# A change to a kernel

A Trainium2 kernel in Tile. Each change is traced through the code before it is run; then its result is given, and at the end why.

## The inputs

From the reference program:

~~~python
D_MODEL = 1024
BATCH = 1
SEQ = 1024
DEPTH = 1
DEC_BATCH = 8
DEC_SEQ = 8
PAST_LEN = 1024
PAGE_SIZE = 128
N_META = 16
ATTN_HEADS = 4
HEAD_DIM = 64
V_DIM = 2 * HEAD_DIM
ATTN_WIDTH = ATTN_HEADS * V_DIM
CONV_WIDTH = D_MODEL - ATTN_WIDTH
QK_COLS = ATTN_HEADS * 2 * HEAD_DIM
IN_COLS = 2 * QK_COLS + ATTN_WIDTH + 3 * CONV_WIDTH
CONV_K = 3
D_FF = 2816
Q_BLOCK = 128
RMS_EPS = 1e-6
SUBLN_EPS = 1e-5
NEG_INF = -1e30
kernel_name = "hymba_diffattn_shortconv_macaron_step"
_drawn_inputs = setup_inputs
def setup_inputs(seed: int = 0) -> dict:
    key = jax.random.key(seed)
    ks = jax.random.split(key, 32)
    n_pages = PAST_LEN // PAGE_SIZE
    n_used = DEC_BATCH * n_pages
    n_pool = n_used + n_used // 4
    f32 = jnp.float32
    def nrm(k, shape, scale):
        return jax.random.normal(k, shape, f32) * scale
    def gain(k):
        return 1.0 + nrm(k, (DEPTH, D_MODEL), 0.05)
    page_table = jax.random.permutation(ks[0], n_pool)[:n_used].reshape(DEC_BATCH, n_pages).astype(jnp.int32)
    return {
        "x_prompt": nrm(ks[1], (BATCH, SEQ, D_MODEL), 1.0),
        "x_sample": nrm(ks[2], (DEC_BATCH, DEC_SEQ, D_MODEL), 1.0),
        "cache_k": nrm(ks[3], (DEPTH, n_pool, PAGE_SIZE, ATTN_HEADS, 2, HEAD_DIM), 1.0),
        "cache_v": nrm(ks[4], (DEPTH, n_pool, PAGE_SIZE, ATTN_HEADS, V_DIM), 1.0),
        "state_conv": nrm(ks[5], (DEPTH, DEC_BATCH, CONV_K - 1, CONV_WIDTH), 1.0),
        "page_table": page_table,
        "meta_tokens": nrm(ks[6], (N_META, D_MODEL), 1.0),
        "ffn1_pre_g": gain(ks[7]),
        "ffn1_w_gate": nrm(ks[8], (DEPTH, D_MODEL, D_FF), D_MODEL ** -0.5),
        "ffn1_w_up": nrm(ks[9], (DEPTH, D_MODEL, D_FF), D_MODEL ** -0.5),
        "ffn1_w_down": nrm(ks[10], (DEPTH, D_FF, D_MODEL), D_FF ** -0.5),
        "ffn1_post_g": gain(ks[11]),
        "mix_pre_g": gain(ks[12]),
        "w_in": nrm(ks[13], (DEPTH, D_MODEL, IN_COLS), D_MODEL ** -0.5),
        "lambda_q1": nrm(ks[14], (DEPTH, HEAD_DIM), 0.1),
        "lambda_k1": nrm(ks[15], (DEPTH, HEAD_DIM), 0.1),
        "lambda_q2": nrm(ks[16], (DEPTH, HEAD_DIM), 0.1),
        "lambda_k2": nrm(ks[17], (DEPTH, HEAD_DIM), 0.1),
        "subln_g": 1.0 + nrm(ks[18], (DEPTH, V_DIM), 0.05),
        "conv_w": nrm(ks[19], (DEPTH, CONV_K, CONV_WIDTH), CONV_K ** -0.5),
        "w_out": nrm(ks[20], (DEPTH, D_MODEL, D_MODEL), D_MODEL ** -0.5),
        "mix_post_g": gain(ks[21]),
        "ffn2_pre_g": gain(ks[22]),
        "ffn2_w_gate": nrm(ks[23], (DEPTH, D_MODEL, D_FF), D_MODEL ** -0.5),
        "ffn2_w_up": nrm(ks[24], (DEPTH, D_MODEL, D_FF), D_MODEL ** -0.5),
        "ffn2_w_down": nrm(ks[25], (DEPTH, D_FF, D_MODEL), D_FF ** -0.5),
        "ffn2_post_g": gain(ks[26]),
    }
def setup_inputs(seed=0):
    import zlib
    import numpy as np
    out = dict(_drawn_inputs(seed))
    spreads = {}
    factors = {'lambda_q1': 8.0, 'subln_g': 2.692, 'ffn2_post_g': 3.556}
    for name, (base, spread) in spreads.items():
        noise = np.random.default_rng([zlib.crc32(name.encode()), seed]).standard_normal(out[name].shape)
        drawn = base * np.exp(spread * noise) if base else spread * noise
        out[name] = __import__('jax').numpy.asarray(drawn.astype(out[name].dtype))
    for name, factor in factors.items():
        out[name] = (out[name] * factor).astype(out[name].dtype)
    return out
~~~

## The kernel

This version passes the check below. Parts that the changes do not touch are left out, as marked.

~~~python
import math
from contextlib import ExitStack, nullcontext
import concourse.bass as bass
import concourse.tile as tile
from concourse import mybir
from concourse._compat import with_exitstack
F32 = mybir.dt.float32
F32R = mybir.dt.float32r
I32 = mybir.dt.int32
AF = mybir.ActivationFunctionType
ALU = mybir.AluOpType
AX = mybir.AxisListType
P = 128
D = 1024
C = D // P
N_META, SEQ = 16, 1024
TP = N_META + SEQ
DB, DT = 8, 8
TS = DB * DT
T = TP + TS
G = 276
HT = 2 * G
H, DH, DV = 4, 64, 128
FF = 2816
NF = FF // P
BLOCKS = (3, 5, 5, 5, 4)
PAGE, NPG = 128, 8
LAMBDA_INIT = 0.8 - 0.6 * math.exp(-0.0)
RMS_EPS, SUBLN_EPS = 1e-6, 1e-5
NQ = 512
PAIRS = [(0, 1), (4, 5), (2, 3), (6, 7), (8, 9), (10, 11),
         (16, 20), (17, 21), (12, 13), (18, 22), (19, 23), (14, 15)]
K_ID, K_MASK, K_MNEW, K_E, K_SEL, K_SGN = 0, 128, 640, 960, 1024, 1088
K_W = 1090
@with_exitstack
def hybrid_step(ctx: ExitStack, tc: tile.TileContext, ins, outs, n_pool):
    nc = tc.nc
    pool = lambda name, bufs, space=None: ctx.enter_context(
        tc.tile_pool(name=name, bufs=bufs, **({"space": space} if space else {})))
# ... lines 40 to 45 left out
    def nm(s):
        uid[0] += 1
        return f"{s}_{uid[0]}"
    f32 = lambda ap: ap.bitcast(F32)
    def enter_psum(**banks):
        entered = []
        for tag, n in banks.items():
            guard = tc.tile_pool(name=f"ps_{tag}", bufs=1, space=bass.MemoryType.PSUM, reuse_waits="tile")
            entered.append((tag, n, guard, guard.__enter__()))
        return [g for _, _, g, _ in entered], {tag: (p, n) for tag, n, _, p in entered}
    def leave(guards):
        for g in guards[::-1]:
            g.__exit__(None, None, None)
    FFN_BANKS = {"mm": 6, "st": 2}
    MIX_BANKS = {"qk": 3, "fl": 1, "po": 2, "sa": 2}
    ps_guard, psum = enter_psum(**FFN_BANKS)
    def bank(tag):
        p, n = psum[tag]
        return p.tile([P, 512], F32, tag=tag, name=nm(tag), bufs=n)
    W = mem.tile([P, 7168], F32R, name="W")
    WR = mem.tile([P, 2560], F32, name="WR")
    wset = W.rearrange("p (j h n) -> p j h n", j=7, h=2)
    wraw = WR[:, :2048].rearrange("p (q n) -> p q n", q=4)
    lay = {}
    def enter_layout():
        guard = tc.tile_pool(name="layout", bufs=1, reuse_waits="tile")
        m = guard.__enter__()
        X = [m.tile([P, 15456], F32R, tag=f"X{p}", name=nm("X")) for p in range(2)]
        Y = [m.tile([P, C * HT], F32, tag=f"Y{p}", name=nm("Y")) for p in range(2)]
        lay.update(guard=guard, pool=m, X=X, Y=Y,
                   x14=[x.rearrange("p (j k t) -> p j k t", j=14, k=4) for x in X],
                   xs=[x.rearrange("p (s h t) -> p s h t", s=14, h=2) for x in X],
                   yv=[y.rearrange("p (c t) -> p c t", c=C) for y in Y],
                   R=[m.tile([P, HT], F32, tag=f"R{p}", name=nm("R")) for p in range(2)])
    enter_layout()
    def res_of(p, c):
        s0 = (8 * (c // 4) + c % 4) * G
        return f32(lay["X"][p][:, s0:s0 + 5 * G]).rearrange("p (s t) -> p s t", t=G)[:, ::4, :]
    def load_res(p, src):
        for c in PAIR_K:
            dma(res_of(p, c), src[:, c, :].rearrange("p (g t) -> p g t", g=2))
    gains = const.tile([P, 6, C], F32, name="gains")
    sync.dma_start(gains, ins["gains"])
    onesD = const.tile([P, P], F32, name="onesD")
    gp.memset(onesD, 1.0 / D)
    misc = const.tile([P, 13], F32, name="misc")
    pt = const.tile([1, DB * NPG], I32, name="pt")
    G_F1PRE, G_F1POST, G_MPRE, G_MPOST, G_F2PRE, G_F2POST = range(6)
    eps_r = const.tile([P, 1], F32, name="eps_r")
    dve.memset(eps_r, RMS_EPS)
    eps_s = const.tile([P, 1], F32, name="eps_s")
    dve.memset(eps_s, SUBLN_EPS)
    sub_g = const.tile([P, 1], F32, name="sub_g")
    lr = const.tile([P, 2], F32, name="lr")
    sgn = const.tile([P, 1], F32, name="sgn")
    ls = const.tile([P, 2], F32, name="ls")
    def other_constants():
        sync.dma_start(misc, ins["misc"])
        sync.dma_start(pt, ins["page_table"])
        for g in (G_F1POST, G_F2POST):
            dve.tensor_scalar(gains[:, g, :], gains[:, g, :], 0.5, None, op0=ALU.mult)
        dve.tensor_scalar(sub_g, misc[:, 12:13], 1.0 - LAMBDA_INIT, None, op0=ALU.mult)
    early = {k: dram.tile([P, 2048], F32, name=f"early_{k}") for k in ("w1", "in", "w2")}
    x_in = [dram.tile([P, C, HT], F32, name=f"x_in{i}") for i in range(2)]
    x_spill = [dram.tile([P, C, HT], F32, name=f"x_spill{i}") for i in range(2)]
    x_mid = [dram.tile([P, C, HT], F32, name=f"x_mid{i}") for i in range(2)]
    hid = [[dram.tile([P, HT], F32, name=f"hid{f}_{p}") for p in range(2)] for f in range(NF)]
    q_spill = [dram.tile([P, T], F32, name=f"q_spill{h}") for h in range(H)]
    k_spill = [dram.tile([P, T], F32, name=f"k_spill{h}") for h in range(H)]
    v_spill = dram.tile([H, P, 9, DV], F32, name="v_spill")
    o_spill = [dram.tile([P, T], F32, name=f"o_spill{k}") for k in range(H)]
    c_spill = [dram.tile([P, T], F32, name=f"c_spill{k}") for k in range(4)]
    last_pe, last_dma = [None], [None]
    def dma(dst, src):
        got = sync.dma_start(dst, src)
        last_dma[0] = got.ins
        return got
    def keep(dst, src):
        gp.dma_start(dst, src)
    def in_turn(f, *args):
        if last_pe[0] is None:
            return f(*args)
        with tc.issue_after(last_pe[0]):
            return f(*args)
    def three(ps, lh, ll, rh, rl, first, last, **kw):
        nc.tensor.matmul(ps, lh, rh, start=first, stop=False, **kw)
        nc.tensor.matmul(ps, lh, rl, start=False, stop=False, **kw)
        last_pe[0] = nc.tensor.matmul(ps, ll, rh, start=False, stop=last, **kw).ins
    def halves(hi, lo, raw, on):
        tc.keep_in_program_order(act.activation(hi, raw, AF.Copy))
        on.tensor_tensor(lo, raw, f32(hi), op=ALU.subtract)
    def temp(tag, n=G, bufs=1):
        return lay["pool"].tile([P, n], F32, tag=tag, name=nm(tag), bufs=bufs)
    def small_tile(tag, shape, bufs=3):
        return small.tile(shape, F32, tag=tag, name=nm(tag), bufs=bufs)
    tables = [None]
    def log_exp():
        if tables[0] == "log_exp":
            return nullcontext()
        tables[0] = "log_exp"
        load = act.preload_act_table_set("natural_log_exp_and_others")
        return tc.issue_after(tc.keep_in_program_order(load).ins)
    def rsqrt(r, ss_ps, q, eps_t, eps):
        with log_exp():
            act.activation(q, ss_ps, AF.Ln, bias=eps_t)
        act.activation(r, q, AF.Exp, scale=-0.5)
        act.activation(q, r, AF.Square, scale=0.5 ** 0.5)
        dve.scalar_tensor_tensor(q, ss_ps, eps, q, op0=ALU.add, op1=ALU.mult)
        dve.scalar_tensor_tensor(r, q, 1.5, r, op0=ALU.subtract, op1=ALU.mult, reverse0=True)
    def mean(ps, x):
        last_pe[0] = nc.tensor.matmul(ps, onesD, x, start=True, stop=True).ins
    def mean_r(r, ss, gs=(0, 1)):
        for g in gs:
            s = slice(g * G, g * G + G)
            ps = bank("st")[:, :G]
            in_turn(mean, ps, ss[:, s])
            rsqrt(r[:, s], ps, temp("sq", bufs=2), eps_r, RMS_EPS)
    def sq_add(ss, src, first, gs=(0, 1)):
        for g in gs:
            s = slice(g * G, g * G + G)
            if first:
                act.activation(ss[:, s], src[:, s], AF.Square)
            else:
                sq = temp("sq", bufs=2)
                act.activation(sq, src[:, s], AF.Square)
                dve.tensor_tensor(ss[:, s], ss[:, s], sq, op=ALU.add)
    J_P1, J_Q5, J_Q6, J_P2, J_Q7, J_P3, J_Q4 = range(7)
    PAIR_K = [0, 4, 1, 5, 2, 6, 3, 7]
    def quarters(p):
        x14, yv = lay["x14"][p], lay["yv"][p]
        for k in range(4):
            b11, b12, b21, b22 = [yv[:, c, g * G:g * G + G] for c in (k, k + 4) for g in range(2)]
            def split(j, raw):
                halves(x14[:, 7 + j, k, :], x14[:, j, k, :], raw, dve)
            t1, t6 = temp("n1", bufs=2), temp("n1", bufs=2)
            dve.tensor_tensor(t1, b11, b12, op=ALU.subtract)
            dve.scalar_tensor_tensor(t6, t1, -1.0, b22, op0=ALU.mult, op1=ALU.subtract)
            split(0, b11)
            split(1, t1)
            t7, t4 = temp("n5"), temp("n1", bufs=2)
            dve.tensor_tensor(t7, b22, b12, op=ALU.subtract)
            dve.scalar_tensor_tensor(t4, t6, -1.0, b21, op0=ALU.mult, op1=ALU.subtract)
            split(2, t6)
            split(3, b21)
            split(4, t7)
            split(5, b22)
            split(6, t4)
            yield
    def heads(p, ready, gain, parts=((0, 1),)):
        ss2 = temp("ss2", HT)
        for gs in parts:
            t = slice(gs[0] * G, gs[-1] * G + G)
            for n, c in enumerate(ready(gs)):
                x = lay["yv"][p][:, c, :]
                sq_add(ss2, x, n == 0, gs)
                act.activation(x[:, t], x[:, t], AF.Copy, scale=gains[:, gain, c:c + 1])
                yield
            yield
            mean_r(lay["R"][p], ss2, gs)
            yield
    class Background:
        def __init__(self, *named):
            self.named = list(named)
        def step(self):
            while self.named:
                if next(self.named[0][1], self) is not self:
                    return
                self.named.pop(0)
        def need(self, name):
            while any(n == name for n, _ in self.named):
                self.step()
    def plain(u, p, raw, use, outer, step):
        def part(cs, gs):
            for c in cs:
                for g in gs:
                    for n in range(2):
                        q = (0, 3)[n] if c < 4 else (1, 2)[n]
                        w = raw[:, q * NQ + c % 4 * P:][:, :P]
                        last_pe[0] = nc.tensor.matmul(banks[n, g], w, lay["yv"][p][:, c, g * G:g * G + G],
                                                      start=c == PAIR_K[0], stop=c == PAIR_K[-1]).ins
        banks = {}
        if outer:
            banks.update({(n, g): bank("mm")[:, :G] for g in range(2) for n in range(2)})
            for n, c in enumerate(PAIR_K):
                in_turn(part, [c], range(2))
                if n:
                    step()
                    if n > 2:
                        step()
            for g in range(2):
                use.plain(g, banks[0, g], banks[1, g])
        else:
            for g in range(2):
                banks.update({(n, g): bank("mm")[:, :G] for n in range(2)})
                for i in range(0, 8, 2):
                    in_turn(part, PAIR_K[i:i + 2], [g])
                    step()
                use.plain(g, banks[0, g], banks[1, g])
    def weights_of(src):
        dma(wraw, src)
    def weights_piece(n):
        a11, a12, a22, a21 = [wraw[:, q, :] for q in range(4)]
        a3 = WR[:, 2048:2560]
        if n == 0:
            tc.keep_in_program_order(dve.tensor_tensor(a3, a11, a21, op=ALU.add))
        elif n == 1:
            tc.keep_in_program_order(dve.tensor_tensor(a21, a21, a22, op=ALU.add))
        elif n == 2:
            tc.keep_in_program_order(dve.tensor_tensor(a11, a11, a21, op=ALU.add))
        elif n == 5:
            tc.keep_in_program_order(dve.tensor_tensor(a12, a12, a11, op=ALU.add))
        halves(wset[:, n, 0, :], wset[:, n, 1, :], (a11, a21, a11, a12, a3, a12, a22)[n], dve)
    STEPS = [("a", J_P1), ("b", J_Q5), ("a", J_Q6), ("c", J_P2), ("a", J_Q7), ("b", J_P3), ("a", J_Q4)]
    def product(ps, p, j, first):
        x14 = lay["x14"][p]
        for k in range(4):
            s = slice(k * P, (k + 1) * P)
            three(ps, wset[:, j, 0, s], wset[:, j, 1, s], x14[:, 7 + j, k, :], x14[:, j, k, :],
                  first and k == 0, k == 3, skip_group_check=True)
    late_raw = f32(W[:, 5120:7168])
    def phase(n, src, early, late, uses, background, loaded=False, tail=iter(())):
        raws = {late: late_raw, 1 - late: WR[:, :2048]}
        if not loaded:
            weights_of(src(1 - late))
        dma(late_raw, early)
        for u, p in [(0, 0), (0, 1), (1, 0)][:2 + late]:
            background.need(("h", p))
            if p and not late:
                for m in range(5):
                    weights_piece(m)
            plain(u, p, raws[u], uses(u, p), p == 0 and u == 0, background.step)
        if late:
            seven([(2, 0), (2, 1), (1, 1)] + [(u, p) for u in range(3, n) for p in range(2)], src, uses, background,
                  tail=tail)
        else:
            seven([(u, p) for u in range(1, n) for p in range(2)], src, uses, background, 5, tail)
    def seven(jobs, src, uses, background, done=0, tail=iter(())):
        if not done:
            weights_of(src(jobs[0][0]))
        for n in range(done, 7):
            weights_piece(n)
        order = [u for i, (u, _) in enumerate(jobs) if i == 0 or jobs[i - 1][0] != u]
        order.pop(0)
        if order:
            weights_of(src(order[0]))
        pending = None
        for i, (u, p) in enumerate(jobs):
            change = i + 1 < len(jobs) and jobs[i + 1][0] != u
            background.need(("x", p))
            use = uses(u, p)
            banks = {}
            def step(n, p=p, use=use, banks=banks):
                tag, j = STEPS[n]
                first = tag not in banks
                if first:
                    banks[tag] = bank("mm")[:, :G]
                in_turn(product, banks[tag], p, j, first)
                use(n, banks[tag])
            def last(step=step, change=change):
                step(6)
                if change:
                    weights_piece(6)
                    order.pop(0)
                    if order:
                        weights_of(src(order[0]))
            for n in range(6):
                step(n)
                if n == 0 and pending:
                    pending()
                if change:
                    weights_piece(n)
                background.step()
                if i == len(jobs) - 1:
                    next(tail, None)
            pending = last
        pending()
# ... lines 322 to 338 left out
        def c11(self, t):
            pass
        c12 = c22 = c11
    def times_r(t, p, g, on):
        on.tensor_tensor(t, t, lay["R"][p][:, g * G:g * G + G], op=ALU.mult)
    class Hidden(Parts):
        def __init__(self, f, p):
            self.f, self.p = f, p
        def gated(self, t, g):
            times_r(t, self.p, g, dve)
            act.activation(t, t, AF.Silu)
            tables[0] = "silu"
            times_r(t, self.p, g, gp)
        def put(self, t, g):
            dma(hid[self.f][self.p][:, g * G:g * G + G], t)
        def c11(self, t):
            self.gated(t, 0)
        def c12(self, t):
            self.gated(t, 1)
            dve.tensor_tensor(t, t, self.n5, op=ALU.mult)
            self.put(t, 1)
        def c21(self, ps):
            dve.scalar_tensor_tensor(self.n1, ps, -1.0, self.n1, op0=ALU.mult, op1=ALU.mult)
            self.put(self.n1, 0)
        def plain(self, g, gate, up):
            t = temp("u")
            dve.tensor_tensor(t, gate, lay["R"][self.p][:, g * G:g * G + G], op=ALU.mult)
            act.activation(t, t, AF.Silu)
            tables[0] = "silu"
            times_r(t, self.p, g, gp)
            dve.tensor_tensor(t, t, up, op=ALU.mult)
            self.put(t, g)
    def down(src, blocks, base, order, place, w_src, reuse, g_post, g_pre, res, dst):
        X, xs, yv, R = lay["X"], lay["xs"], lay["yv"], lay["R"]
        nb = len(blocks)
        items = [(p, b, q) for p in range(2) for b in range(nb) for q in order(p, b)]
        loads = items[:4 * nb] if reuse else items
        raw_step = 1024 if reuse else 1280
        inputs = [(p, b, i) for p in range(2) for b in range(nb) for i in range(blocks[b])]
        wt, raws, put = {}, [], []
        def key(p, b, q):
            return (0 if reuse else p), b, q
        def load_item():
            if loads:
                p, b, q = loads.pop(0)
                raw = WR[:, len(loads) % 2 * raw_step:][:, :256 * blocks[b]]
                dma(raw, w_src(b, q))
                raws.append((p, b, q, raw))
        def split_item():
            if raws:
                p, b, q, raw = raws.pop(0)
                w = 256 * blocks[b]
                lo, hi = place(p, b, q)[:, :w], place(p, b, q)[:, w:2 * w]
                halves(hi, lo, raw, dve)
                wt[p, b, q] = lo, hi
        def load_input():
            p, b, i = inputs.pop(0)
            slot = xs[p][:, base(b) + i]
            dma(f32(slot[:, 0, :]), src(b, i, p))
            put.append(slot)
        def split_input():
            slot = put.pop(0)
            halves(slot[:, 1, :], slot[:, 0, :], f32(slot[:, 0, :]), dve)
        def sums(p, b, q, dd, g):
            ps = bank("mm")[:, :G]
            n = blocks[b]
            w = wt[key(p, b, q)]
            t = slice(g * G, g * G + G)
            for i in range(n):
                s = slice(i * 256 + dd * P, i * 256 + dd * P + P)
                x = xs[p][:, base(b) + i]
                three(ps, w[1][:, s], w[0][:, s], x[:, 1, t], x[:, 0, t], i == 0, i == n - 1)
            return ps
        def tiles(p, b):
            if p and b == nb - 1:
                return [(q, dd, g) for g in range(2) for q in order(p, b) for dd in range(2)]
            return [(q, dd, g) for q in order(p, b) for dd in range(2) for g in range(2)]
        def ready(p, gs):
            mean_r(R[p], R[p], gs)
            t = slice(gs[0] * G, gs[-1] * G + G)
            for c in PAIR_K:
                x = yv[p][:, c, t]
                tc.keep_in_program_order(dve.scalar_tensor_tensor(x, x, gains[:, g_post, c:c + 1], R[p][:, t], op0=ALU.mult,
                                                                  op1=ALU.mult))
                x3 = x.rearrange("p (g t) -> p g t", t=G)
                tc.keep_in_program_order(dve.tensor_tensor(x3, x3, res_of(p, c)[:, gs[0]:gs[-1] + 1], op=ALU.add))
                dma(dst[p][:, c, t], x)
                yield c
        def junction(p):
            parts = ((0,), (1,)) if p else ((0, 1),)
            if g_pre is None:
                return [(("h", p), (None for gs in parts for _ in ready(p, gs)))]
            return [(("h", p), heads(p, lambda gs: ready(p, gs), g_pre, parts)), (("x", p), quarters(p))]
        def begin():
            for n in range(blocks[0]):
                load_input()
            load_item()
            load_item()
            yield
            yield
            for n in range(max(blocks[0], 3)):
                if n < 3:
                    split_item()
                    load_item()
                if n < blocks[0]:
                    split_input()
                yield
        def run():
            first, second = Background(), Background()
            done = 0
            for p in range(2):
                for b in range(nb):
                    if b == nb - 1:
                        load_res(p, res[p])
                    for n, (q, dd, g) in enumerate(tiles(p, b)):
                        d = 2 * q + dd
                        s = slice(g * G, g * G + G)
                        ps = in_turn(sums, p, b, q, dd, g)
                        y = yv[p][:, d, s]
                        if b == 0:
                            act.activation(y, ps, AF.Copy)
                        else:
                            dve.tensor_tensor(y, y, ps, op=ALU.add)
                        if b == nb - 1:
                            sq_add(R[p], yv[p][:, d, :], d == 2 * order(p, b)[0], (g,))
                        if n % 4 == 3:
                            item = 4 * b + n // 4 - 4 * nb
                            for _ in range({-5: 2, -4: 0}.get(item, 1)):
                                split_item()
                                load_item()
                        done += 1
                        while inputs and len(put) < 4 and done >= 16 * (
                                inputs[0][0] * nb + (inputs[0][1] - 1 if inputs[0][1] > 1 else -9)):
                            load_input()
                        while put and (2 * sum(blocks) - len(inputs) - len(put)) * 16 * nb < (done + 16) * sum(blocks):
                            split_input()
                        if n % 4 == 3 if nb > 2 else n % 2 if b else n < 10:
                            first.step()
                        if p and b == nb - 1 and g:
                            second.step()
                        if p and b == nb - 1 and n == 7:
                            second = Background(*junction(1))
                if p == 0:
                    first = Background(*junction(0))
            while first.named:
                first.step()
            return second
        return begin(), run
    def ffn_down(w, res, dst, g_post, g_pre):
        nb = len(BLOCKS)
        def place(p, b, q):
            if (p, b) == (0, 0) and q < 3:
                return lay["X"][0][:, 10848 + 1536 * q:][:, :1536]
            if (b, q) == (nb - 1, 3):
                return lay["X"][1][:, 13088:15136]
            n = (4 * b + q + p) % 3
            return W[:, 2560 * n:][:, :2560] if n < 2 else lay["X"][1][:, 11040:13600]
        starts = [sum(BLOCKS[:b]) for b in range(nb)]
        return down(lambda b, i, p: hid[starts[b] + i][p], BLOCKS, lambda b: 0 if b % 2 else 5, lambda p, b: range(4),
                    place, lambda b, q: ins[f"{w}_dn{b}"][q], False, g_post, g_pre, res, dst)
    def entering(p):
        for c in PAIR_K:
            yield c
    dma(lay["yv"][0][:, 0, :], ins["x0"][:, 0, :])
    weights_of(ins["w1_gu"][0])
    for c in PAIR_K[1:]:
        dma(lay["yv"][0][:, c, :], ins["x0"][:, c, :])
    dma(early["w1"], ins["w1_gu"][1])
    for c in PAIR_K:
        dma(lay["yv"][1][:, c, :], ins["x1"][:, c, :])
    background = Background((("h", 0), heads(0, lambda gs: entering(0), G_F1PRE)),
                            (("h", 1), heads(1, lambda gs: entering(1), G_F1PRE)),
                            (("x", 0), quarters(0)), (("x", 1), quarters(1)))
    background.need(("h", 0))
    other_constants()
    for p in range(2):
        dma(x_in[p], ins[f"x{p}"])
    begin, run = ffn_down("w1", x_in, x_spill, G_F1POST, G_MPRE)
    phase(NF, lambda f: ins["w1_gu"][f], early["w1"], 1, Hidden, background, loaded=True, tail=begin)
    dma(early["in"], ins["w_in"][0])
    dma(early["w2"], ins["w2_gu"][0])
    for _ in begin:
        pass
    background = run()
    Y = lay["Y"]
    ov = [Y[0][:, 1104 * n:1104 * n + 1104] for n in range(4)]
    class Unit2(Parts):
        def __init__(self, u, p):
            self.units, self.p = PAIRS[u], p
            if u >= 4:
                self.rows = [ov[2 * (u % 2) + n] for n in range(2)]
        def put(self, n, g, src, on, scale=None):
            u, s = self.units[n], slice(g * G, g * G + G)
            t = slice(self.p * HT + g * G, self.p * HT + g * G + G)
            r = lay["R"][self.p][:, s]
            if u >= 8:
                to = self.rows[n][:, t]
            elif scale or on is None:
                to = temp("n1", bufs=2) if scale else temp("u")
            else:
                to = src
            if scale:
                dve.scalar_tensor_tensor(to, src, scale, r, op0=ALU.mult, op1=ALU.mult)
            else:
                (on or dve).tensor_tensor(to, src, r, op=ALU.mult)
            if u < 4:
                keep(q_spill[u][:, t], to)
            elif u < 8:
                keep(outs["k_t"][u - 4][:, t], to)
                keep(k_spill[u - 4][:, t], to)
        def c11(self, t):
            self.put(0, 0, t, gp)
        def c22(self, t):
            self.put(1, 1, t, gp)
        def c12(self, t):
            self.put(0, 1, t, gp)
        def c21(self, ps):
            self.put(1, 0, ps, dve, -1.0)
            if self.units[0] >= 8:
                for n, u in enumerate(self.units):
                    keep(outs["v_t"][u - 8][:, self.p * HT:self.p * HT + HT], self.rows[n][:, self.p * HT:self.p * HT + HT])
                    if self.p:
                        store_values(u - 8, self.rows[n])
        def plain(self, g, *both):
            for n, ps in enumerate(both):
                self.put(n, g, ps, None)
    def store_values(h, x):
        ident = Y[1][:, 2304:2304 + P]
        if h == 0:
            dma(ident, ins["consts"][:, K_ID:K_ID + P])
        v = Y[1][:, 1152 * (h % 2):][:, :1152].rearrange("p (j e) -> p j e", j=9)
        for j0, j1, n in ((0, 4, P), (4, 8, P), (8, 9, 80)):
            ps = bank("st")
            for j in range(j0, j1):
                nc.tensor.transpose(ps[:n, (j - j0) * P:(j - j0 + 1) * P], x[:, j * P:j * P + n], ident)
            act.activation(v[:n, j0:j1, :], ps[:n, :(j1 - j0) * P].rearrange("p (j e) -> p j e", j=j1 - j0), AF.Copy)
        keep(v_spill[h, :, 0:8, :], v[:, 0:8, :])
        keep(v_spill[h, :80, 8, :], v[:80, 8, :])
# ... lines 577 to 597 left out
            gp.tensor_tensor(y[:, p * HT:p * HT + HT], y[:, p * HT:p * HT + HT], lay["R"][p], op=ALU.mult)
# ... lines 599 to 604 left out
        def __init__(self, j, p):
            self.j, self.p = j, p
        def into(self, g):
            return cu[:, 2 + self.p * HT + g * G:][:, :G]
        def c12(self, t):
            if (self.j, self.p) == (0, 0):
                gp.memset(cu[:, 0:2], 0.0)
                keep(state, ins["state"])
                for i in range(2):
                    gp.tensor_tensor(rr[i], lay["R"][i], lay["R"][i], op=ALU.mult)
            dve.tensor_tensor(t, t, self.n5, op=ALU.mult)
            gp.tensor_tensor(self.into(1), t, rr[self.p][:, G:], op=ALU.mult)
        def c21(self, ps):
            dve.scalar_tensor_tensor(self.n1, ps, -1.0, self.n1, op0=ALU.mult, op1=ALU.mult)
            gp.tensor_tensor(self.into(0), self.n1, rr[self.p][:, :G], op=ALU.mult)
            if self.p == 1:
                conv_ready(self.j)
    class Gated(Parts):
        def __init__(self, j, p):
            self.j, self.p = j, p
            self.o = [co[2 * p], co[2 * p + 1]]
        def put(self, n, g, t):
            y = cy[n][:, self.p * HT + g * G:][:, :G]
            gp.tensor_tensor(self.o[n][:, g * G:g * G + G], t, y, op=ALU.mult)
        def c11(self, t):
            self.put(0, 0, t)
        def c22(self, t):
            self.put(1, 1, t)
        def c12(self, t):
            self.put(0, 1, t)
        def c21(self, ps):
            dve.scalar_tensor_tensor(self.o[1][:, :G], ps, -1.0, cy[1][:, self.p * HT:][:, :G], op0=ALU.mult, op1=ALU.mult)
            for n in range(2):
                keep(c_spill[self.j + n][:, self.p * HT:self.p * HT + HT], self.o[n])
    def mixer_unit(u, p):
        if u < 6:
            return Unit2(u, p)
        return Gated(2 * (u // 9), p) if u in (8, 11) else Product({6: 0, 7: 1, 9: 2, 10: 3}[u], p)
    phase(12, lambda u: ins["w_in"][u], early["in"], 0, mixer_unit, background)
    leave(ps_guard)
    lay["guard"].__exit__(None, None, None)
    ps_guard, psum = enter_psum(**MIX_BANKS)
    mix_guard = tc.tile_pool(name="mix", bufs=1, reuse_waits="tile")
    mix = mix_guard.__enter__()
    def ring(name, n, w, dt=F32):
        return [mix.tile([P, w], dt, tag=f"{name}{x}", name=nm(name)) for x in range(n)]
    Q = [ring("q0", 4, TP, F32R), None]
    vs = ring("vs0", 1, 1152)
    qs_t, = ring("qs", 1, 1024)
    qs = qs_t.rearrange("p (h b q) -> p h b q", h=H, b=DB)
    ks = ring("ks", 1, 320)[0].rearrange("p (h k) -> p h k", h=H)
    v_new = ring("v_new", 1, 512)[0][:80]
    kpages = ring("kp", 8, 512)
    s_p, = ring("s_p", 1, 1104)
    s_at = ring("s_at", 1, 576)[0].rearrange("p (j q) -> p j q", j=9)
    s_ob, = ring("s_ob", 1, 512)
    s_comb, = ring("s_comb", 1, 64)
    o_t, = ring("o_s", 1, 256)
    o_s = o_t.rearrange("p (h b q) -> p h b q", h=H, b=DB)
    qt = ring("qt", 4, TS)
    vpages = ring("vp", 8, 512)
    Q[1] = ring("q1", 4, TP, F32R)
    vbuf = [v.rearrange("p (j e) -> p j e", j=9) for v in vs + ring("vs1", 1, 1152)]
    pbuf = ring("p", 6, TP)
    abuf = [a.rearrange("p (j q) -> p j q", j=9) for a in ring("at", 4, 1152)]
    tq = ring("t", 10, 256)
    onesV, = ring("onesV", 1, P)
    cst = WR[:, 1470:]
    gp.memset(onesV, 1.0 / DV)
    ident = cst[:, K_ID:K_ID + P]
    turn = {}
    def of(ring, name):
        turn[name] = turn.get(name, -1) + 1
        return ring[turn[name] % len(ring)]
    dma(cst, ins["consts"])
    def load_qk(h):
        for lo, src in zip(Q[h % 2][:2], (q_spill[h], k_spill[h])):
            dma(f32(lo), src[:, :TP])
    def split_qk(h, n):
        lo, hi = Q[h % 2][n::2]
        halves(hi, lo, f32(lo), dve)
    def load_v(h):
        dma(vbuf[h % 2][:, 0:8, :], v_spill[h, :, 0:8, :])
        dma(vbuf[h % 2][:N_META, 8, :], v_spill[h, :N_META, 8, :])
    load_qk(0)
    for h in range(H):
        dma(qt[h], q_spill[h][:, TP:T])
        dma(ks[:, h, :], k_spill[h][:, T - 80:T])
    load_v(0)
    for n in range(2):
        split_qk(0, n)
    def mixer_constants():
        lamv, lt = of(tq, "t").rearrange("p (n d) -> p n d", n=4), of(tq, "t")[:, :128].rearrange("p (n d) -> p n d", n=2)
        dma(lamv, ins["lams"].to_broadcast([P, 4, DH]))
        dve.tensor_tensor(lt, lamv[:, 0::2, :], lamv[:, 1::2, :], op=ALU.mult)
        dve.tensor_reduce(ls, lt, op=ALU.add, axis=AX.X)
        act.activation(ls, ls, AF.Exp)
        dve.memset(lr[:, 0:1], 1.0)
        dve.scalar_tensor_tensor(lr[:, 1:2], ls[:, 1:2], -LAMBDA_INIT, ls[:, 0:1], op0=ALU.add, op1=ALU.subtract)
        dve.scalar_tensor_tensor(sgn, cst[:, K_SGN + 1:K_SGN + 2], lr[:, 1:2], cst[:, K_SGN:K_SGN + 1],
                                 op0=ALU.mult, op1=ALU.add)
    mixer_constants()
    def sample_inputs():
        gp.memset(qs_t, 0.0)
        for h in range(H):
            t = qt[h]
            for m in range(2):
                r = slice(m * DH, (m + 1) * DH)
                for odd in range(2):
                    c0 = 16 * odd + 8 * m
                    gp.tensor_copy(qs[r, h, odd::2, c0:c0 + 8], t[r].rearrange("p (b q) -> p b q", b=DB)[:, odd::2, :])
            dma(v_new[:, h * DV:(h + 1) * DV], v_spill[h, :80, 8, :])
    def sub_norm(po, ps, n, dst):
        sq, r, q, o = [of(tq, "t")[:, :n] for _ in range(4)]
        act.activation(sq, po, AF.Square)
        nc.tensor.matmul(ps, onesV, sq, start=True, stop=True)
        rsqrt(r, ps, q, eps_s, SUBLN_EPS)
        dve.scalar_tensor_tensor(o, po, sub_g, r, op0=ALU.mult, op1=ALU.mult)
        keep(dst, o)
    def prompt_jobs(h):
        pairs = {}
# ... lines 726 to 796 left out
        return [(lambda _, qi=qi: scores(qi), weights, lambda aw, qi=qi: flip(aw, qi)) for qi in (8, 6, 7, 4, 5, 2, 3, 0, 1)]
    def pages(cache, ring, name, slots):
        with tc.issue_after(last_dma[0]):
            pgs = [sync.value_load(pt[0:1, n:n + 1], min_val=0, max_val=n_pool - 1) for n in slots]
        got = []
        for pg in pgs:
            t = of(ring, name)
            dma(t, ins[cache][bass.ds(pg, 1)].rearrange("o p f -> (o p) f"))
            got.append(t)
        return got
    kt, vt, sp, so = {}, {}, {}, {}
    def load_keys(pair, x):
        kt[pair, x] = pages("cache_k", kpages, "kp", [(2 * pair + i) * NPG + 4 * x + g for i in range(2) for g in range(4)])
    def load_values(pair, x):
        vt[pair, x] = pages("cache_v", vpages, "vp", [(2 * pair + i) * NPG + 4 * g + 2 * x + j
                                                      for i in range(2) for g in range(2) for j in range(2)])
# ... lines 813 to 863 left out
    def sample_gather(pair):
        ps = bank("sa")
        for h in range(H):
            last_pe[0] = nc.tensor.matmul(ps[:, h * 16:h * 16 + 16], s_ob[:, h * DV:(h + 1) * DV],
                                          cst[:, K_SEL + 16 * h:K_SEL + 16 * h + 16], start=True, stop=True).ins
        dve.tensor_copy(o_s[:, :, 2 * pair:2 * pair + 2, :], ps[:, :64].rearrange("p (h b q) -> p h b q", h=H, b=2))
    def advance(running, new):
        nxt = []
        for job, got in running + [(j, None) for j in new]:
            got = job[0](got)
            if job[1:]:
                nxt.append((job[1:], got))
        return nxt
    def sample_norm():
        sps = bank("sa")
        sq, r, q, o = [of(tq, "t")[:, :256] for _ in range(4)]
        act.activation(sq, o_t, AF.Square)
        nc.tensor.matmul(sps[:, :256], onesV, sq, start=True, stop=True)
        rsqrt(r, sps[:, :256], q, eps_s, SUBLN_EPS)
        dve.scalar_tensor_tensor(o, o_t, sub_g, r, op0=ALU.mult, op1=ALU.mult)
        for h in range(H):
            keep(o_spill[h][:, TP:T], o[:, h * TS:h * TS + TS])
    last_pair = DB // 2 - 1
    def stage(kind, *at):
        in_turn({"s": sample_scores, "w": sample_weights, "v": sample_values, "g": sample_gather}[kind], *at)
        if kind == "s" and at != (last_pair, 1):
            load_keys(*(at[0] + at[1], 1 - at[1]))
        if kind == "v" and at != (last_pair, 1):
            load_values(at[0] + at[1], 1 - at[1])
    turns = [("s", 0, 0), ("s", 0, 1), ("w", 0)]
# ... lines 894 to 897 left out
    turns = [t for t in turns if t]
    jobs = [job for h in range(H) for job in prompt_jobs(h)]
    running = []
    load_keys(0, 0)
    sample_inputs()
    load_values(0, 0)
    n_turns = len(turns)
    for step, job in enumerate(jobs):
        nxt = step // 9 + 1
        if nxt < H:
            if step % 9 == 2:
                load_qk(nxt)
                load_v(nxt)
            if step % 9 in (5, 6):
                split_qk(nxt, step % 9 - 5)
        running = advance(running, [job])
        while turns and (n_turns - len(turns)) * 30 < (step - 1) * n_turns:
            stage(*turns.pop(0))
            if not turns:
                sample_norm()
    while running:
        running = advance(running, [])
    leave(ps_guard)
    mix_guard.__exit__(None, None, None)
    ps_guard, psum = enter_psum(**FFN_BANKS)
    enter_layout()
    last_pe[0] = None
    both = lambda b, i, p: (o_spill if b else c_spill)[i][:, p * HT:p * HT + HT]
    def place(p, b, q):
        if q == 0:
            return W[:, 2048 * b:][:, :2048]
        return lay["X"][b][:, 8832 + 2048 * (q - 1):][:, :2048]
    begin, run = down(both, (4, 4), lambda b: 4 * b, lambda p, b: (1, 2, 3, 0) if p and not b else (0, 1, 2, 3), place,
                      lambda b, q: ins["w_out"][b, q], True, G_MPOST, G_F2PRE, x_spill, x_mid)
    for _ in begin:
        pass
    background = run()
    begin, run = ffn_down("w2", x_mid, [outs["y0"], outs["y1"]], G_F2POST, None)
    phase(NF, lambda f: ins["w2_gu"][f], early["w2"], 0, Hidden, background, tail=begin)
    for _ in begin:
        pass
    run().need(("h", 1))
    lay["guard"].__exit__(None, None, None)
    leave(ps_guard)
def _launch(arrays, n_pool):
    import concourse.bacc as bacc
    nc = bacc.Bacc("TRN2", target_bir_lowering=False, num_devices=1)
    ins = {k: nc.dram_tensor(f"in_{k}", v.shape, mybir.dt.from_np(v.dtype), kind="ExternalInput").ap()
           for k, v in arrays.items()}
    shapes = {"k_t": (H, P, T), "v_t": (H, P, T), "conv_p": (P, 4, 2), "conv_s": (P, 4, DB, 2)}
    shapes |= {f"y{i}": (P, C, HT) for i in range(2)}
    outs = {k: nc.dram_tensor(f"out_{k}", s, F32, kind="ExternalOutput").ap() for k, s in shapes.items()}
    with tile.TileContext(nc, schedule_with_timeline_sim=True) as tc:
        hybrid_step(tc, ins, outs, n_pool)
    return nc
def _lay_out(np, i):
    f = np.float32
    g = lambda a: np.ascontiguousarray(a)
    x = np.concatenate([i["meta_tokens"], i["x_prompt"][0], i["x_sample"].reshape(TS, D)], 0)
    xt = x.T.reshape(C, P, T).transpose(1, 0, 2)
    a = {f"x{n}": g(xt[:, :, n * HT:(n + 1) * HT]) for n in range(2)}
    cols = lambda w: w.reshape(C, P, -1, P).transpose(2, 1, 0, 3).reshape(-1, P, 1024)
    quarters = lambda u, v: np.stack([u[..., :NQ], u[..., NQ:], v[..., NQ:], v[..., :NQ]], -2)
    rows = lambda w: g(w.reshape(-1, P, 4, 256).transpose(2, 1, 0, 3).reshape(4, P, -1))
    for n, s in (("w1", "ffn1"), ("w2", "ffn2")):
        a[f"{n}_gu"] = g(quarters(cols(i[f"{s}_w_gate"][0]), cols(i[f"{s}_w_up"][0])))
# ... lines 964 to 1016 left out
~~~

## The check

Each version is built for the chip and then run in the instruction-level simulator with its race detector on. The run must end, and the outputs must be finite and agree with the reference within bounds. A version can fail by a data race, a semaphore race, a deadlock, NaN or inf, wrong values, a read of memory that it has not written, or a refusal by the build. The simulator fills memory that was never written with NaN and refuses most reads of bytes that still belong to an earlier tile. Tile gives a tile its slot at its first write; tiles of one tag take their slots in the order in which the code first writes them, while other ready work may be reordered; a deadlock over slots is found when the kernel is built. The race detector takes semaphore waits and drains, with what follows from them, as order. Queue order serves between TensorE's matmuls and transposes, except in the row-tile case below; on another engine it does not order a compute instruction's write after an earlier compute instruction's read, whatever the distance. It also counts as data races, when nothing orders them, two engines on one PSUM bank and 32-partition quadrant, reads included; two matmuls from different row tiles of one tiling mode into one bank and quadrant; and two Pool instructions in which different Q7 cores both read or both write the same 16 partitions, the cores being counted from each operand's start partition. A wait on an engine's compute instruction covers its earlier compute instructions. Most reads of SBUF or PSUM bytes last written under another tensor's name are refused, padding included.

## Change 1, to the kernel above

~~~diff
--- before.py
+++ after.py
@@ -115,7 +115,7 @@
     v_spill = dram.tile([H, P, 9, DV], F32, name="v_spill")
     o_spill = [dram.tile([P, T], F32, name=f"o_spill{k}") for k in range(H)]
     c_spill = [dram.tile([P, T], F32, name=f"c_spill{k}") for k in range(4)]
-    last_pe, last_dma = [None], [None]
+    last_pe, last_dma, last_load = [None], [None], [None]
     def dma(dst, src):
         got = sync.dma_start(dst, src)
         last_dma[0] = got.ins
@@ -191,8 +191,9 @@
             split(5, b22)
             split(6, t4)
             yield
+    sums_of = {}
     def heads(p, ready, gain, parts=((0, 1),)):
-        ss2 = temp("ss2", HT)
+        ss2 = sums_of[p] = temp("ss2", HT)
         for gs in parts:
             t = slice(gs[0] * G, gs[-1] * G + G)
             for n, c in enumerate(ready(gs)):
@@ -200,9 +201,6 @@
                 sq_add(ss2, x, n == 0, gs)
                 act.activation(x[:, t], x[:, t], AF.Copy, scale=gains[:, gain, c:c + 1])
                 yield
-            yield
-            mean_r(lay["R"][p], ss2, gs)
-            yield
     class Background:
         def __init__(self, *named):
             self.named = list(named)
@@ -211,6 +209,8 @@
                 if next(self.named[0][1], self) is not self:
                     return
                 self.named.pop(0)
+        def upto(self, name):
+            return lambda: self.step() if any(n == name for n, _ in self.named) else None
         def need(self, name):
             while any(n == name for n, _ in self.named):
                 self.step()
@@ -223,6 +223,11 @@
                         w = raw[:, q * NQ + c % 4 * P:][:, :P]
                         last_pe[0] = nc.tensor.matmul(banks[n, g], w, lay["yv"][p][:, c, g * G:g * G + G],
                                                       start=c == PAIR_K[0], stop=c == PAIR_K[-1]).ins
+        def rms(p, gs):
+            if p in sums_of:
+                mean_r(lay["R"][p], sums_of[p], gs)
+                if gs[-1]:
+                    del sums_of[p]
         banks = {}
         if outer:
             banks.update({(n, g): bank("mm")[:, :G] for g in range(2) for n in range(2)})
@@ -232,6 +237,7 @@
                     step()
                     if n > 2:
                         step()
+            rms(p, (0, 1))
             for g in range(2):
                 use.plain(g, banks[0, g], banks[1, g])
         else:
@@ -240,9 +246,11 @@
                 for i in range(0, 8, 2):
                     in_turn(part, PAIR_K[i:i + 2], [g])
                     step()
+                rms(p, (g,))
                 use.plain(g, banks[0, g], banks[1, g])
     def weights_of(src):
         dma(wraw, src)
+        last_load[0] = last_dma[0]
     def weights_piece(n):
         a11, a12, a22, a21 = [wraw[:, q, :] for q in range(4)]
         a3 = WR[:, 2048:2560]
@@ -267,16 +275,21 @@
         raws = {late: late_raw, 1 - late: WR[:, :2048]}
         if not loaded:
             weights_of(src(1 - late))
-        dma(late_raw, early)
-        for u, p in [(0, 0), (0, 1), (1, 0)][:2 + late]:
+        with tc.issue_after(last_load[0]):
+            dma(late_raw, early)
+        jobs = [(0, 0), (0, 1), (1, 0)][:2 + late]
+        for u, p in jobs:
             background.need(("h", p))
-            if p and not late:
+            if (u, p) == jobs[-1]:
+                if late:
+                    weights_of(src(2))
                 for m in range(5):
                     weights_piece(m)
-            plain(u, p, raws[u], uses(u, p), p == 0 and u == 0, background.step)
+            last = ("x", 1) if (u, p) == jobs[-1] else ("x", 0) if p else ("h", 1)
+            plain(u, p, raws[u], uses(u, p), p == 0 and u == 0, background.upto(last))
         if late:
-            seven([(2, 0), (2, 1), (1, 1)] + [(u, p) for u in range(3, n) for p in range(2)], src, uses, background,
-                  tail=tail)
+            seven([(2, 0), (2, 1), (1, 1)] + [(u, p) for u in range(3, n) for p in range(2)], src, uses, background, 5,
+                  tail)
         else:
             seven([(u, p) for u in range(1, n) for p in range(2)], src, uses, background, 5, tail)
     def seven(jobs, src, uses, background, done=0, tail=iter(())):
@@ -368,14 +381,15 @@
             times_r(t, self.p, g, gp)
             dve.tensor_tensor(t, t, up, op=ALU.mult)
             self.put(t, g)
-    def down(src, blocks, base, order, place, w_src, reuse, g_post, g_pre, res, dst):
+    def down(src, blocks, base, order, place, w_src, reuse, g_post, g_pre, res, dst, have=()):
         X, xs, yv, R = lay["X"], lay["xs"], lay["yv"], lay["R"]
         nb = len(blocks)
         items = [(p, b, q) for p in range(2) for b in range(nb) for q in order(p, b)]
         loads = items[:4 * nb] if reuse else items
         raw_step = 1024 if reuse else 1280
         inputs = [(p, b, i) for p in range(2) for b in range(nb) for i in range(blocks[b])]
-        wt, raws, put = {}, [], []
+        wt, raws, put = dict(have), [], []
+        loads = [n for n in loads if n not in wt]
         def key(p, b, q):
             return (0 if reuse else p), b, q
         def load_item():
@@ -395,6 +409,7 @@
             p, b, i = inputs.pop(0)
             slot = xs[p][:, base(b) + i]
             dma(f32(slot[:, 0, :]), src(b, i, p))
+            last_load[0] = last_dma[0]
             put.append(slot)
         def split_input():
             slot = put.pop(0)
@@ -436,11 +451,14 @@
             load_item()
             yield
             yield
-            for n in range(max(blocks[0], 3)):
-                if n < 3:
+            if have:
+                for n in range(blocks[0]):
+                    split_input()
+            for n in range(3):
+                if n or not have:
                     split_item()
                     load_item()
-                if n < blocks[0]:
+                if not have:
                     split_input()
                 yield
         def run():
@@ -474,8 +492,10 @@
                             split_input()
                         if n % 4 == 3 if nb > 2 else n % 2 if b else n < 10:
                             first.step()
-                        if p and b == nb - 1 and g:
+                        if p and b == nb - 1 and n > 8:
                             second.step()
+                            if n == 15:
+                                second.step()
                         if p and b == nb - 1 and n == 7:
                             second = Background(*junction(1))
                 if p == 0:
@@ -669,7 +689,7 @@
     abuf = [a.rearrange("p (j q) -> p j q", j=9) for a in ring("at", 4, 1152)]
     tq = ring("t", 10, 256)
     onesV, = ring("onesV", 1, P)
-    cst = WR[:, 1470:]
+    cst, = ring("cst", 1, K_W)
     gp.memset(onesV, 1.0 / DV)
     ident = cst[:, K_ID:K_ID + P]
     turn = {}
@@ -910,6 +930,12 @@
                 load_v(nxt)
             if step % 9 in (5, 6):
                 split_qk(nxt, step % 9 - 5)
+        if step == 4:
+            dma(WR[:, :1024], ins["w_out"][0, 0])
+        if step == 12:
+            w = W[:, 1024:2048], W[:, 0:1024]
+            halves(w[0], w[1], WR[:, :1024], dve)
+            first_w = {(0, 0, 0): (w[1], w[0])}
         running = advance(running, [job])
         while turns and (n_turns - len(turns)) * 30 < (step - 1) * n_turns:
             stage(*turns.pop(0))
@@ -928,7 +954,7 @@
             return W[:, 2048 * b:][:, :2048]
         return lay["X"][b][:, 8832 + 2048 * (q - 1):][:, :2048]
     begin, run = down(both, (4, 4), lambda b: 4 * b, lambda p, b: (1, 2, 3, 0) if p and not b else (0, 1, 2, 3), place,
-                      lambda b, q: ins["w_out"][b, q], True, G_MPOST, G_F2PRE, x_spill, x_mid)
+                      lambda b, q: ins["w_out"][b, q], True, G_MPOST, G_F2PRE, x_spill, x_mid, first_w)
     for _ in begin:
         pass
     background = run()
~~~

### Trace

1. The diff, hunk by hunk.
 - `last_load` joins `last_pe` and `last_dma`.
 - `heads` stores its `ss2` tile (tag `ss2`, `HT` columns, default `bufs=1`) in `sums_of[p]` and loses `mean_r(lay["R"][p], ss2, gs)`.
 - `Background.upto` is new. `plain` gains `rms`, called after the matmul loop and before `use.plain`.
 - `weights_of` sets `last_load`. `phase` puts `late_raw`'s DMA behind it, loads `src(2)` and splits pieces 0-4 before the last plain job, and `seven` starts at 5.
 - `down` takes `have`. `load_input` sets `last_load`, and `begin` is reordered when `have` is given.
 - `second` steps at n 9 to 15, twice at 15.
 - `cst` moves from `WR` to its own ring (1090 columns).
 - `w_out[0, 0]` is loaded and split into `W[:, 0:2048]` during the mixer, and passed as `first_w`.

2. Names. `first_w` is assigned at `step == 12` of 36 jobs, before `down` reads it. `last_load[0]` is set before `phase` uses it: by the opening `weights_of(ins["w1_gu"][0])` when `loaded=True`, otherwise by `weights_of(src(1 - late))`. For `(0,0,0)`, `place` gives `W[:, :2048]`, low half first. `halves(w[0], w[1], ...)` puts hi at 1024:2048 and lo at 0:1024, and the tuple `(w[1], w[0])` is (lo, hi), as `sums` expects. These agree.

3. Early weights with `late=1`. Does splitting before `plain(1, 0)` overwrite what it reads? That job reads `late_raw`, `W[:, 5120:7168]`. Pieces 0-4 write `W[:, 0:5120]`. Pieces 5 and 6 come in `seven`, after the plain matmuls in program order, where Tile tracks the overlap. `weights_of(src(2))` overwrites `WR[:, :2048]` after `plain(0, 1)`, its last reader. `seven` with 5 done skips its own load, and `order.pop(0)` still drops unit 2. Clean.

4. `cst` space. The printed mix rings sum to about 152 KB with the new 4,360 bytes. The layout pool, closed before it, holds at least 123,648 + 35,328 + 4,416 bytes. Freeing `WR` for `w_out` is consistent with this move. No space fault is visible.

5. The moved `mean_r`, first phase. Tag `ss2` has one slot. `need(("h", 0))` exhausts `heads(0)`, pops it, and the same `step` enters `heads(1)`, whose first `sq_add` writes a second `ss2` tile. That write waits for release of the first tile, whose last readers are now the two mean matmuls in `rms(0, (0, 1))`, later in the code. Does that lock? The next `heads(1)` pieces take both slots of tag `sq` (`bufs=2`) and wait for `ss2`. The mean matmuls need only `ss2` tile 0, two free `st` banks, and their place after the plain matmuls, which read `yv[0]`. None needs `heads(1)`. After them tile 0 is released, `heads(1)` goes on, and the `sq` tiles for `rsqrt` follow in order. This phase can proceed.

6. The same move at the w1 down to w_in junction. `junction(0)` runs `heads(0)` inside `run`. Its `ss2` tile, call it S0, is now read last by `rms(0, (0, 1))` in `plain(0, 0)` of `phase(12, ...)`. `junction(1)` makes `heads(1)` with parts `((0,), (1,))`, and its tile S1 wants the same single slot.

7. Running p = 1, b = 4 by hand; `tiles` gives g = 0 for n 0-7 and g = 1 for n 8-15.
 - n = 7: `second` is made. n = 8: `sq_add` writes `R[1]` g = 1 directly (first).
 - n = 9: the run's `sq_add` takes an `sq` tile. `second.step()` does `mean_r(R[1], R[1], (0,))`, then for c = 0 the first write of S1, which must wait for S0.
 - n = 10: the run's `sq` tile A is written, added to `R[1]` and released. The step for c = 4 writes `sq` tile B, and `dve.tensor_tensor(ss[:, s], ss[:, s], sq, ...)` needs S1, so B stays held.
 - n = 11: run tile C passes through the other slot. The step for the third c writes tile D, held like B. Both `sq` slots are now taken by tiles waiting for S1.
 - n = 12: the run's `sq` tile E, for `R[1]` g = 1, comes behind B and D in the tag and has no slot. n = 13, 14 and 15 queue behind it. So `R[1]` g = 1 cannot be completed until S1 gets its slot.
 - Steps at 9-15 plus the extra one make eight, exactly the eight c of part `(0,)`.

8. Who frees S0? `return second` hands over `heads(1)` at the end of part 0. `phase` finds `need(("h", 0))` satisfied and enters `plain(0, 0, outer)`. At n = 1, `step()` is `upto(("h", 1))`, which resumes `heads(1)` in part `(1,)`. `ready` calls `mean_r(R[1], R[1], (1,))`, and `in_turn(mean, ps, ss[:, s])` issues a matmul that reads `R[1]` g = 1 and becomes `last_pe[0]`. The following `in_turn(part, ...)` calls are put behind it on TensorE by `issue_after`, and `rms(p, (0, 1))` stands after the whole loop, so its matmuls are behind it too.

9. Closing the ring: the g = 1 mean of `R[1]` waits for the sums of n = 12-15; those wait for `sq` slots; the slots wait for S1's slot; S1 waits for S0's release; S0's release waits for the mean matmul in `rms(0, ...)`; that is ordered behind the g = 1 mean of `R[1]`. Can reordering break it? Tag order is fixed by first write, the PE edge by `issue_after`, and the rest are data dependences, so no. In the version before, `heads(0)` read S0 itself, before `second` existed, so S0 was released early and no such edge ran forward.

10. Could S1 be placed elsewhere? `temp("ss2", HT)` leaves `bufs=1`, and no layout pool is reopened between `run` and `phase(12, ...)`. The left-out lines (`scores`, `weights`, `conv_ready` and others) do not lie on this path.

11. Remaining places. `rms` runs before `use.plain` reads `R`, and `del sums_of[p]` occurs only once `gs[-1]` is 1, so stale sums are not reused. In `begin` with `have`, the four inputs are split and two of the loaded weight items follow. These hold.

12. Weighing: the only fault found is a cycle over the `ss2` and `sq` slots and the TensorE issue order, present on every schedule. It is met when the kernel is built, ahead of any numerical outcome. The forecast is a deadlock found at the build.

Verdict before the run: it deadlocks (chance of passing: 6 in 100).

### Result

The version deadlocked.

~~~text
DeadlockException: Deadlock detected!
Tile ss2_552_8269 (needed by I-8281, InstActivation from kernel.py::167) is waiting for a slot of tag 'ss2' of pool 'layout' (bufs=1); all of that tag's slots are held by ss2_439_6873.
Tile sq_562_8345 (needed by I-8346, InstActivation from kernel.py::170) is waiting for a slot of tag 'sq' of pool 'layout' (bufs=2); all of that tag's slots are held by sq_557_8303, sq_560_8327.
If the tiles on a line above must be live at the same time, raise bufs= for their tag or give some of them another tag.
  line 1030, in kernel: nc = _launch(arrays, n_pool)
  line 976, in _launch: with tile.TileContext(nc, schedule_with_timeline_sim=True) as tc:
~~~

## Trying a fix

Steps 6 to 9 found it: ss2_439_6873 is S0, ss2_552_8269 is S1, and sq_557_8303 and sq_560_8327 are B and D, blocking sq_562_8345, which is E. A repair must read S0 before `second` starts; a second `ss2` slot would need 2,208 bytes.

~~~diff
--- before.py
+++ after.py
@@ -498,4 +498,6 @@
                                 second.step()
                         if p and b == nb - 1 and n == 7:
+                            if 0 in sums_of:
+                                mean_r(R[0], sums_of.pop(0))
                             second = Background(*junction(1))
                 if p == 0:
~~~

By n = 7 of the last block `heads(0)` has ended in both junctions: 16 steps come earlier with five blocks, 10 with two, and nine suffice. Both mean matmuls then precede S1, and `pop` makes the later `rms(0, ...)` skip. The opening phase keeps its deferred mean. No space is added. The risk is a second fault that the deadlock hid, in the `w_out` preload or the early weights; both read clean. Chance of passing: 77 in 100.

The patched version gave wrong values.

~~~text
output 0 (1, 1024, 1024): relative error 7.251e-01 (under 2e-2 is asked for); farthest at (0, 552, 962): 13.762356758117676 for -1.6210122108459473
output 1 (8, 8, 1024): relative error 1.057e+00 (under 2e-2 is asked for); farthest at (1, 6, 912): 9.667847633361816 for -2.8459763526916504
output 2 (1, 1, 1040, 4, 2, 64): relative error 7.014e-07 (under 2e-2 is asked for); farthest at (0, 0, 482, 2, 0, 11): -2.6285042762756348 for -2.6285088062286377
output 3 (1, 1, 1040, 4, 128): relative error 7.013e-07 (under 2e-2 is asked for); farthest at (0, 0, 415, 1, 84): 2.485666036605835 for 2.485661506652832
output 4 (1, 1, 2, 512): relative error 1.094e-06 (under 2e-2 is asked for); farthest at (0, 0, 1, 77): -5.183678150177002 for -5.1836838722229
[cut]
~~~

### A second try, on top of the first

The deadlock is gone, and a fault that it hid shows: outputs 0 and 1 are far off, outputs 2 to 4 are right, and the message is cut. Position 552 is column 568, in half 1. In the `w_out` down, half 1 uses the weights of b = 0, q = 1 to 3 from `X[0]` up to n = 11; q = 0 lies in `W`. `n < 10` gives ten steps there. `heads(0)` formerly had ten yields. Change 1 removed two, so n = 8 pops it and runs `quarters(0)` for k = 0, n = 9 for k = 1. These overwrite `X[0]` before the sums of n = 9 to 11 are traced. One repair is to hold `quarters(0)` until those sums stand. With five blocks only p = 0 keeps weights in `X[0]`.

~~~diff
--- before.py
+++ after.py
@@ -491,5 +491,5 @@
                         while put and (2 * sum(blocks) - len(inputs) - len(put)) * 16 * nb < (done + 16) * sum(blocks):
                             split_input()
-                        if n % 4 == 3 if nb > 2 else n % 2 if b else n < 10:
+                        if n % 4 == 3 if nb > 2 else n % 2 if b else n < 8:
                             first.step()
                         if p and b == nb - 1 and n > 8:
~~~

Eight steps in block 0 serve exactly the eight yields of `heads(0)`, so `quarters(0)` starts at n = 1 of block 1, as in the kernel before the change. All squares are in S0 by then, so the mean at n = 7 remains complete. No slot or byte is added. The remaining risk is the preload into `W` during the mixer, whose left-out lines may use `W` or `WR`. Chance of passing: 88 in 100.

The patched version passed the check.

The run confirms both edits together, though not on a chip. No run tested `n < 8` without the first edit, but the last two versions differ in that line alone, so it is what removed the wrong values. The first try's "must read S0 before `second` starts" is stricter than the ring of step 9: the ring is also open if S0's mean stands ahead of the g = 1 mean of `R[1]` on TensorE. The patch cures the deadlock and the overwriting of `X[0]`. It gives up the deferred mean of p = 0 in both junctions; the opening phase keeps it. The first forecast's "both read clean" named the `w_out` preload and early weights as the places of risk, while the hidden fault lay in the step count.

## Why change 1 failed

The deciding rule is that a tag's slots go in the order of first write, while `issue_after` fixes the order on TensorE. It follows that a tile's last read must not be ordered behind work that needs the tile waiting for its slot; with one slot that is the next tile of its tag. Before the change the mean stood inside `heads`, so the old tile was read before its successor existed.

The second fault follows from program order. Tile makes a read see what the code wrote last, so an overwrite that is traced before a read changes the values, and no race or deadlock reports it. Before the change the ten yields of `heads(0)` took up the ten steps of block 0, and `quarters(0)` began in block 1.

On a chip. The build stops while the instructions are being ordered, so no program exists and nothing reaches a chip.

The trace in hindsight. Steps 7 to 9 decided the deadlock, and they hold. The 152 KB of step 4 recounts to 152,264 bytes. The message bears out step 10: `bufs=1`, pool `layout`. The later builds also got past the first phase of step 5, as it forecast.

The trace missed the second fault. Step 1 notes the lost `mean_r` but not the two lost `yield` lines, and no step counts when `quarters(0)` begins in the `w_out` down. Step 12 therefore weighed the deadlock alone. Both faults can be counted from printed lines; no deciding step rested on left-out lines. The patched version passed with the preload and the early weights in place.

To carry over. When a tile's last read moves later in the code, check whether the tile that is to take its slot (with one slot, the next of its tag) is first written before that read, and whether the read is ordered, by `issue_after` or by any other dependence, behind work that needs that later tile, or behind work that needs slots held by instructions waiting for it. When a generator loses yields, recount where the work queued after it begins, and what that work overwrites.
